# A change to a kernel

A Trainium2 kernel in Tile. Each change is traced through the code before it is run; then its result is given, and at the end why.

## The inputs

From the reference program:

~~~python
D_MODEL = 1024
BATCH = 1
SEQ = 512
DEPTH = 2
PLE_DIM = 256
ROPE_THETA = 10000.0
NORM_EPS = 1e-6
Q_BLOCK = 128
RET_WIDTH = D_MODEL // 2
RET_HEADS = 8
RET_HEAD_DIM = RET_WIDTH // RET_HEADS
RET_CHUNK = 128
S5_WIDTH = D_MODEL - RET_WIDTH
S5_GROUP = 16
S5_GROUPS = S5_WIDTH // S5_GROUP
S5_STATE = 64
EVEN_IN_WIDTH = 4 * RET_WIDTH + S5_WIDTH
MIX_WIDTH = RET_WIDTH + S5_WIDTH
DIFF_HEADS = 8
DIFF_QK_DIM = 64
DIFF_V_DIM = 2 * DIFF_QK_DIM
DIFF_QK_WIDTH = DIFF_HEADS * 2 * DIFF_QK_DIM
DIFF_WIDTH = DIFF_HEADS * DIFF_V_DIM
DIFF_IN_WIDTH = 2 * DIFF_QK_WIDTH + DIFF_WIDTH
FFN_HIDDEN = -(-8 * D_MODEL // (3 * 256)) * 256
N_EVEN = (DEPTH + 1) // 2
N_ODD = DEPTH // 2
kernel_name = "hybrid_retention_s5_diffattn_block"
_first_inputs = setup_inputs
_narrow_inputs = setup_inputs
~~~

The reference program's inputs, by name, type and shape:

~~~text
x: float32 [1, 512, 1024]
p: float32 [2, 1, 512, 256]
norm_mix: float32 [2, 1024]
norm_ffn: float32 [2, 1024]
norm_ple: float32 [2, 1024]
ret_s5_w_in: float32 [1, 1024, 2560]
ret_s5_w_out: float32 [1, 1024, 1024]
s5_lambda_re: float32 [1, 32, 64]
s5_lambda_im: float32 [1, 32, 64]
s5_b_re: float32 [1, 32, 64, 16]
s5_b_im: float32 [1, 32, 64, 16]
s5_c_re: float32 [1, 32, 16, 64]
s5_c_im: float32 [1, 32, 16, 64]
s5_d: float32 [1, 32, 16]
s5_log_step: float32 [1, 32]
s5_w_glu: float32 [1, 512, 512]
diff_w_qkv: float32 [1, 1024, 3072]
diff_w_o: float32 [1, 1024, 1024]
diff_lambda_q1: float32 [1, 64]
diff_lambda_k1: float32 [1, 64]
diff_lambda_q2: float32 [1, 64]
diff_lambda_k2: float32 [1, 64]
diff_subln: float32 [1, 128]
ffn_w_gate: float32 [2, 1024, 2816]
ffn_w_up: float32 [2, 1024, 2816]
ffn_w_down: float32 [2, 2816, 1024]
ple_w_proj: float32 [2, 256, 1024]
ple_w_gate: float32 [2, 1024, 1024]
final_norm: float32 [1024]
~~~

## The kernel

This version passes the check below.

~~~python
import math
from contextlib import ExitStack
import numpy as np
import concourse.bass as bass
from concourse import mybir
from concourse._compat import with_exitstack
F32 = mybir.dt.float32
F32R = mybir.dt.float32r
I32 = mybir.dt.int32
AF = mybir.ActivationFunctionType
ALU = mybir.AluOpType
AX = mybir.AxisListType.X
PSUM = bass.MemoryType.PSUM
DRAM = bass.MemoryType.DRAM
P = 128
D = 1024
S = 512
NT = S // P
KD = D // P
FH = 2816
NFT = FH // P
FA = 12
EPS = 1e-6
MAGIC = 12582912.0
TWO_PI = 2.0 * math.pi
INV_2PI = float(np.float32(1.0 / TWO_PI))
SIN_SCALE = 6.283185
LAMBDA_INIT = 0.8 - 0.6 * math.exp(-0.3)
NEG = -1.0e30
def _chop(x, bits):
    m, e = math.frexp(x)
    return math.ldexp(math.floor(m * 2 ** bits) / 2 ** bits, e)
C1 = _chop(TWO_PI, 11)
C2 = _chop(TWO_PI - C1, 11)
C3 = TWO_PI - C1 - C2
C23 = TWO_PI - C1
LOG2E = math.log2(math.e)
LN2A = _chop(math.log(2.0), 15)
LN2B = math.log(2.0) - LN2A
CONST0 = {}
_off = 0
for _n, _w in (("ident", 128), ("cos", 256), ("sin", 256), ("ones", 128)):
    CONST0[_n] = (_off, _w)
    _off += _w
CONST0_W = _off
CONST1 = {}
_off = 0
for _n, _w in (("gv", 32), ("go", 32), ("tri", 128), ("kvec", 17), ("offs", 34), ("nvec", 64),
               ("sgn", 1), ("eye16", 16), ("lre", 32), ("lim", 32), ("lst", 32), ("dsk", 32)):
    CONST1[_n] = (_off, _w)
    _off += _w
CONST1_W = _off
@with_exitstack
def trunk(ctx: ExitStack, tc, A, out, stop=None, tap=None):
    nc = tc.nc
    V, G, AC, PE, SP = nc.vector, nc.gpsimd, nc.scalar, nc.tensor, nc.sync
    cpool = ctx.enter_context(tc.tile_pool(name="cpool", bufs=1))
    wpool = ctx.enter_context(tc.tile_pool(name="wpool", bufs=5))
    rpool = ctx.enter_context(tc.tile_pool(name="rpool", bufs=3))
    hpool = ctx.enter_context(tc.tile_pool(name="hpool", bufs=1))
    spool = ctx.enter_context(tc.tile_pool(name="spool", bufs=3))
    psum = ctx.enter_context(tc.tile_pool(name="psum", bufs=1, space=PSUM))
    rings = {}
    def banks(**tags):
        rings.clear()
        n = 0
        for tag, w in tags.items():
            rings[tag] = [n, w, 0]
            n += w
    def f(t):
        return t.bitcast(F32)
    def bank(tag="mm"):
        r = rings[tag]
        n = f"b{(r[0] + r[2] % r[1]) // 2}"
        r[2] += 1
        return psum.tile([P, 512], F32, tag=n, name=n, bufs=2)
    def split(hi, lo, src, hi_eng=AC, lo_eng=V):
        if hi_eng is AC:
            AC.copy(out=hi, in_=src)
        else:
            hi_eng.tensor_copy(out=hi, in_=src)
        lo_eng.tensor_tensor(out=lo, in0=src, in1=f(hi), op=ALU.subtract)
    on_pool = [0]
    def wload(ap, lo_eng=V, parts=1):
        if on_pool[0] > 0:
            on_pool[0] -= 1
            lo_eng = G
        raw = rpool.tile([P, 1024], F32, tag="raw", name="raw")
        hi = wpool.tile([P, 1024], F32R, tag="whi", name="whi")
        lo = wpool.tile([P, 1024], F32R, tag="wlo", name="wlo")
        w = 1024 // parts
        for i in range(parts):
            cs = slice(i * w, (i + 1) * w)
            SP.dma_start(out=raw[:, cs], in_=ap[:, cs])
            split(hi[:, cs], lo[:, cs], raw[:, cs], lo_eng=lo_eng)
        return hi, lo
    def mm3(o, sh, sl, mh, ml, start, stop):
        PE.matmul(o, lhsT=sh, rhs=mh, start=start, stop=False)
        PE.matmul(o, lhsT=sh, rhs=ml, start=False, stop=False)
        PE.matmul(o, lhsT=sl, rhs=mh, start=False, stop=stop)
    def rsqrt_eps(dst, src, w):
        G.tensor_tensor(out=dst, in0=src, in1=mhalf[:, :w], op=ALU.pow)
    c0 = cpool.tile([P, CONST0_W], F32, name="c0")
    def k0(n):
        o, w = CONST0[n]
        return c0[:, o:o + w]
    ident = k0("ident")
    ones = k0("ones")
    cosT = k0("cos").rearrange("p (t d) -> p t d", t=NT)
    sinT = k0("sin").rearrange("p (t d) -> p t d", t=NT)
    mhalf = cpool.tile([P, 32], F32, name="mhalf")
    V.memset(mhalf, -0.5)
    hold = []
    ss = hpool.tile([P, 8, NT, 2], F32, name="ss")
    rst = hpool.tile([P, 8, NT], F32, name="rst")
    xh = hpool.tile([P, KD, S], F32R, name="xh")
    xl = hpool.tile([P, KD, S], F32R, name="xl")
    def sumsq(i, t, c):
        junk = spool.tile([P, 512], F32, tag="junk", name="junk", bufs=1)
        AC.activation(junk, hold[0][:, t, c * 512:(c + 1) * 512], AF.Square, scale=1.0 / 32.0,
                      accum_out=ss[:, i, t, c:c + 1])
    def rstd_of(i, t):
        m = spool.tile([P, 1], F32, tag="ms", name="ms")
        V.tensor_scalar(out=m, in0=ss[:, i, t, 0:1], scalar1=ss[:, i, t, 1:2], scalar2=EPS,
                        op0=ALU.add, op1=ALU.add)
        rsqrt_eps(rst[:, i, t:t + 1], m, 1)
    def open_norm(i):
        st = ExitStack()
        pool = st.enter_context(tc.tile_pool(name=f"norm{i}", bufs=1, side="left", reuse_waits="tile"))
        gain = pool.tile([P, D], F32, tag="gain", name="gain")
        SP.dma_start(out=gain, in_=A["gains"][i])
        def scaled(t):
            rstd_of(i, t)
            y = pool.tile([P, D], F32, tag="y", name="y", bufs=2)
            for c in range(2):
                cs = slice(c * 512, (c + 1) * 512)
                V.scalar_tensor_tensor(out=y[:, cs], in0=hold[0][:, t, cs], scalar=rst[:, i, t:t + 1], in1=gain[:, cs],
                                       op0=ALU.mult, op1=ALU.mult)
            return y
        def norm_t(t):
            y = scaled(t)
            for c in range(2):
                b = bank("tr")
                for j in range(4):
                    k = 4 * c + j
                    PE.transpose(out=b[:, j * P:(j + 1) * P], in_=y[:, k * P:(k + 1) * P], identity=ident)
                bv = b.rearrange("p (j n) -> p j n", j=4)
                split(xh[:, 4 * c:4 * c + 4, t * P:(t + 1) * P], xl[:, 4 * c:4 * c + 4, t * P:(t + 1) * P], bv)
        def out_t(t):
            y = scaled(t)
            SP.dma_start(out=out[t * P:(t + 1) * P, :], in_=y)
        norms.append(st)
        return norm_t if i < 5 else out_t
    norms = []
    def close_norm():
        norms.pop().close()
    def gemm_parts(xh, xl, pieces, kpp, evac, k0=0, lo_engs=(V,), last=(), ring="mm"):
        w = [wload(a, lo_engs[i % len(lo_engs)]) for i, a in enumerate(pieces)]
        wk = []
        for (hi, lo), n in zip(w, kpp):
            for j in range(n):
                wk.append((hi[:, j * 512:(j + 1) * 512], lo[:, j * 512:(j + 1) * 512]))
        n = len(wk)
        order = [k for k in range(n) if k not in last] + list(last)
        def part(t):
            b = bank(ring)
            for i, k in enumerate(order):
                mm3(b, xh[:, k0 + k, t * P:(t + 1) * P], xl[:, k0 + k, t * P:(t + 1) * P],
                    wk[k][0], wk[k][1], i == 0, i == n - 1)
            evac(t, b)
        def all_k():
            bs = [bank() for t in range(NT)]
            for k in range(n):
                for t in range(NT):
                    mm3(bs[t], xh[:, k0 + k, t * P:(t + 1) * P], xl[:, k0 + k, t * P:(t + 1) * P],
                        wk[k][0], wk[k][1], k == 0, k == n - 1)
            for t in range(NT):
                evac(t, bs[t])
        return part, all_k
    def gemm_nat(xh, xl, pieces, kpp, evac, t_outer=True, k0=0, lo_engs=(V,), last=(), ring="mm"):
        part, all_k = gemm_parts(xh, xl, pieces, kpp, evac, k0, lo_engs, last, ring)
        if t_outer:
            for t in range(NT):
                part(t)
        else:
            all_k()
    def rotary(dst, b, t, scalar, pool, bufs=2):
        t1 = pool.tile([P, 512], F32, tag="rt1", name="rt1", bufs=bufs)
        t2 = pool.tile([P, 512], F32, tag="rt2", name="rt2")
        bv = b.rearrange("p (g d) -> p g d", d=64)
        cb = cosT[:, t:t + 1, :].to_broadcast([P, 8, 64])
        s0 = sinT[:, t:t + 1, 0:32].to_broadcast([P, 8, 32])
        s1 = sinT[:, t:t + 1, 32:64].to_broadcast([P, 8, 32])
        t1v = t1.rearrange("p (g d) -> p g d", d=64)
        t2v = t2.rearrange("p (g d) -> p g d", d=64)
        V.scalar_tensor_tensor(out=t1v, in0=bv, scalar=scalar, in1=cb, op0=ALU.mult, op1=ALU.mult)
        V.scalar_tensor_tensor(out=t2v[:, :, 0:32], in0=bv[:, :, 32:64], scalar=scalar, in1=s0, op0=ALU.mult, op1=ALU.mult)
        V.scalar_tensor_tensor(out=t2v[:, :, 32:64], in0=bv[:, :, 0:32], scalar=scalar, in1=s1, op0=ALU.mult, op1=ALU.mult)
        G.tensor_tensor(out=dst, in0=t1, in1=t2, op=ALU.add)
    def residual_evac(i, c, do_sq=True, after=None):
        def ev(t, b):
            hs = hold[0][:, t, c * 512:(c + 1) * 512]
            V.tensor_tensor(out=hs, in0=b, in1=hs, op=ALU.add)
            if do_sq:
                sumsq(i, t, c)
            if after is not None:
                after(t)
        return ev
    def finish():
        ov = out.rearrange("(t p) d -> p t d", p=P)
        for t in range(NT):
            SP.dma_start(out=ov[:, t, :], in_=hold[0][:, t, :])
    dr = ctx.enter_context(tc.tile_pool(name="dr", bufs=1, space=DRAM))
    pjd = [dr.tile([NT, P, D], F32, name=f"pj{L}") for L in range(2)]
    def lazy(mk):
        parts = []
        def go(t):
            if not parts:
                parts.append(mk())
            parts[0](t)
        return [lambda t=t: go(t) for t in range(NT)]
    def ple_proj(L):
        def mk():
            ph, pl_ = wload(A["pT"][L])
            w = [wload(A["ple_proj"][L, c]) for c in range(2)]
            def part(t):
                pj = rpool.tile([P, 1024], F32, tag="raw", name="raw")
                for c in range(2):
                    b = bank()
                    for k in range(2):
                        ks = slice(k * 512 + t * P, k * 512 + (t + 1) * P)
                        ws = slice(k * 512, (k + 1) * 512)
                        mm3(b, ph[:, ks], pl_[:, ks], w[c][0][:, ws], w[c][1][:, ws], k == 0, k == 1)
                    AC.copy(out=pj[:, c * 512:(c + 1) * 512], in_=b)
                SP.dma_start(out=pjd[L][t], in_=pj)
            return part
        return lazy(mk)
    def mixer0():
        banks(mm=4, tr=2, sx=2)
        l0 = ExitStack()
        pl = l0.enter_context(tc.tile_pool(name="l0", bufs=1, side="right"))
        c1 = pl.tile([P, CONST1_W], F32, name="c1")
        def k1(n):
            o, w = CONST1[n]
            return c1[:, o:o + w]
        g0c = pl.tile([P, KD], F32, name="g0c")
        AC.copy(out=rst[:, 0, 0:1], in_=mhalf[:, 0:1])
        AC.dma_start(out=g0c, in_=A["g0c"])
        wu = []
        acc = pl.tile([P, 512], F32, tag="rt2", name="rt2")
        for pc in range(4):
            raw = rpool.tile([P, 1024], F32, tag="raw", name="raw")
            parts = 2 if pc == 0 else 1
            if parts == 1:
                SP.dma_start(out=raw, in_=A["xT"][pc])
            for j in range(2):
                k = 2 * pc + j
                rs = raw[:, j * 512:(j + 1) * 512]
                if parts == 2:
                    SP.dma_start(out=rs, in_=A["xT"][pc][:, j * 512:(j + 1) * 512])
                AC.activation(xh[:, k, :], rs, AF.Copy, scale=g0c[:, k:k + 1])
                V.scalar_tensor_tensor(out=xl[:, k, :], in0=rs, scalar=g0c[:, k:k + 1], in1=f(xh[:, k, :]),
                                       op0=ALU.mult, op1=ALU.subtract)
                if k == 0:
                    AC.activation(acc, rs, AF.Square, scale=1.0 / 32.0)
                else:
                    sq = pl.tile([P, 512], F32, tag="rt1", name="rt1", bufs=2)
                    AC.activation(sq, rs, AF.Square, scale=1.0 / 32.0)
                    G.tensor_tensor(out=acc, in0=acc, in1=sq, op=ALU.add)
            wu.append(wload(A["w_in"][4, pc], parts=parts))
            if pc == 0:
                SP.dma_start(out=c0, in_=A["const0"])
                SP.dma_start(out=c1, in_=A["const1"])
        sb0 = bank("sx")
        for t in range(NT):
            PE.matmul(sb0[:, t:t + 1], lhsT=acc[:, t * P:(t + 1) * P], rhs=ones[:, 0:1], start=True, stop=True)
        ms0 = spool.tile([P, NT], F32, tag="ms0", name="ms0", bufs=1)
        V.tensor_scalar(out=ms0, in0=sb0[:, 0:NT], scalar1=EPS, scalar2=None, op0=ALU.add)
        r0 = rst[:, 7, :]
        rsqrt_eps(r0, ms0, NT)
        rb = bank("sx")
        dg = pl.tile([P, NT, P], F32, tag="rt1", name="rt1", bufs=2)
        V.tensor_tensor(out=dg, in0=ident.unsqueeze(1).to_broadcast([P, NT, P]),
                        in1=r0.unsqueeze(2).to_broadcast([P, NT, P]), op=ALU.mult)
        PE.matmul(rb, lhsT=ones, rhs=dg.rearrange("p t x -> p (t x)"), start=True, stop=True)
        rbc = pl.tile([P, 512], F32, tag="rq", name="rq", bufs=2)
        AC.copy(out=rbc, in_=rb)
        ub = [bank() for _ in range(4)]
        for k in range(KD):
            whi, wlo = wu[k // 2]
            for ft in range(4):
                cs = slice((k % 2) * 512 + ft * P, (k % 2) * 512 + (ft + 1) * P)
                mm3(ub[ft], whi[:, cs], wlo[:, cs], xh[:, k, :], xl[:, k, :], k == 0, k == KD - 1)
        qT = pl.tile([P, 4, S], F32, name="qT")
        kT = pl.tile([P, 4, S], F32, name="kT")
        vh = pl.tile([P, NT, 512], F32R, name="vh")
        vl = pl.tile([P, NT, 512], F32R, name="vl")
        su = dr.tile([4, 8, 8, 16, 64], F32, name="su")
        sy = dr.tile([4, 8, 16, 8, 64], F32, name="sy")
        gs = pl.tile([P, NT, 512], F32, name="gs")
        def part0(c):
            return gemm_parts(xh, xl, [A["w_in"][c, i] for i in range(4)], [2] * 4,
                              lambda t, b: evs[c](t, b), lo_engs=(V, G))[0]
        parts = [part0(0)]
        s5 = ExitStack()
        sp = s5.enter_context(tc.tile_pool(name="s5", bufs=1, side="right"))
        for ft in range(4):
            uT = sp.tile([P, 8, 64], F32, tag=("Z", "X", "AT", "KK")[ft], name="uT")
            V.tensor_tensor(out=uT.rearrange("p j n -> p n j"), in0=ub[ft].rearrange("p (n j) -> p n j", j=8),
                            in1=rbc.rearrange("p (n j) -> p n j", j=8), op=ALU.mult)
            SP.dma_start(out=su[ft].rearrange("j g c n -> (g c) j n"), in_=uT)
        tsl = lambda n, w=32, bufs=1: sp.tile([P, w], F32, tag=n, name=n, bufs=bufs)
        lre, lim = k1("lre"), k1("lim")
        TT = lambda e, o, a, b, op: e.tensor_tensor(out=o, in0=a, in1=b, op=op)
        dl, a_, rd = tsl("dl"), tsl("a_"), tsl("rd")
        xs, xn, xr, xp = tsl("xs"), tsl("xn"), tsl("xr"), tsl("xp")
        xi = sp.tile([P, 32], I32, name="xi")
        def exp32(dst, src):
            V.tensor_scalar(out=xs, in0=src, scalar1=-87.0, scalar2=88.0, op0=ALU.max, op1=ALU.min)
            V.tensor_scalar(out=xn, in0=xs, scalar1=LOG2E, scalar2=None, op0=ALU.mult)
            V.tensor_scalar(out=xn, in0=xn, scalar1=MAGIC, scalar2=MAGIC, op0=ALU.add, op1=ALU.subtract)
            V.scalar_tensor_tensor(out=xr, in0=xn, scalar=-LN2A, in1=xs, op0=ALU.mult, op1=ALU.add)
            V.scalar_tensor_tensor(out=xr, in0=xn, scalar=-LN2B, in1=xr, op0=ALU.mult, op1=ALU.add)
            V.tensor_scalar(out=xp, in0=xr, scalar1=1.0 / math.factorial(8), scalar2=None, op0=ALU.mult)
            for i in range(7, 0, -1):
                V.scalar_tensor_tensor(out=xp, in0=xp, scalar=1.0 / math.factorial(i), in1=xr, op0=ALU.add, op1=ALU.mult)
            V.tensor_scalar(out=xp, in0=xp, scalar1=1.0, scalar2=None, op0=ALU.add)
            V.tensor_scalar(out=xi, in0=xn, scalar1=127.0, scalar2=8388608.0, op0=ALU.add, op1=ALU.mult)
            V.tensor_tensor(out=dst, in0=xp, in1=xi.bitcast(F32), op=ALU.mult)
        exp32(dl, k1("lst"))
        TT(V, a_, lim, dl, ALU.mult)
        TT(V, rd, lre, dl, ALU.mult)
        n1, r_ = tsl("n1"), tsl("r_")
        V.tensor_scalar(out=n1, in0=a_, scalar1=INV_2PI, scalar2=None, op0=ALU.mult)
        V.tensor_scalar(out=n1, in0=n1, scalar1=MAGIC, scalar2=MAGIC, op0=ALU.add, op1=ALU.subtract)
        V.scalar_tensor_tensor(out=r_, in0=n1, scalar=-C1, in1=a_, op0=ALU.mult, op1=ALU.add)
        V.scalar_tensor_tensor(out=r_, in0=n1, scalar=-C2, in1=r_, op0=ALU.mult, op1=ALU.add)
        V.scalar_tensor_tensor(out=r_, in0=n1, scalar=-C3, in1=r_, op0=ALU.mult, op1=ALU.add)
        bh = sp.tile([P, 32], F32R, name="bh")
        bl = tsl("bl")
        V.tensor_scalar(out=bh, in0=r_, scalar1=INV_2PI, scalar2=None, op0=ALU.mult)
        V.scalar_tensor_tensor(out=bl, in0=f(bh), scalar=-C1, in1=r_, op0=ALU.mult, op1=ALU.add)
        V.scalar_tensor_tensor(out=bl, in0=f(bh), scalar=-C23, in1=bl, op0=ALU.mult, op1=ALU.add)
        V.tensor_scalar(out=bl, in0=bl, scalar1=INV_2PI, scalar2=None, op0=ALU.mult)
        def frac(dst, tmp, eng=V):
            V.tensor_scalar(out=tmp, in0=dst, scalar1=MAGIC, scalar2=MAGIC, op0=ALU.add, op1=ALU.subtract)
            eng.tensor_tensor(out=dst, in0=dst, in1=tmp, op=ALU.subtract)
        kv = k1("kvec")
        mag = sp.tile([P, 17, 32], F32, tag="mag", name="mag")
        ph = sp.tile([P, 17, 32], F32, tag="tmp2", name="tmp2")
        tmpA = sp.tile([P, 1152], F32, tag="tmp", name="tmp")
        LM = sp.tile([P, 2, 17, 32], F32, tag="LM", name="LM")
        kvb = kv.unsqueeze(2).to_broadcast([P, 17, 32])
        def gb(x):
            return x.unsqueeze(1).to_broadcast([P, 17, 32])
        V.memset(mag[:, 0:1], 1.0)
        V.memset(mag[:, 16:17], 1.0)
        exp32(mag[:, 1], rd)
        for i in range(2, 9):
            TT(V, mag[:, i], mag[:, i // 2], mag[:, i - i // 2], ALU.mult)
        for i in range(1, 8):
            V.tensor_copy(out=mag[:, 16 - i], in_=mag[:, i])
        t17 = tmpA[:, 0:544].rearrange("p (k g) -> p k g", k=17)
        TT(G, ph, gb(f(bh)), kvb, ALU.mult)
        frac(ph, t17, G)
        TT(G, t17, gb(bl), kvb, ALU.mult)
        TT(G, ph, ph, t17, ALU.add)
        offs = k1("offs").rearrange("p (v k) -> p v k", v=2)
        for v in range(2):
            TT(G, LM[:, v], ph, offs[:, v].unsqueeze(2).to_broadcast([P, 17, 32]), ALU.add)
            frac(LM[:, v], t17, G)
        cs1 = sp.tile([P, 2, 32], F32, name="cs1")
        cst = sp.tile([P, 2, 32], F32, name="cst")
        V.tensor_copy(out=cs1[:, 1], in_=ph[:, 1])
        V.tensor_scalar(out=cs1[:, 0], in0=ph[:, 1], scalar1=0.25, scalar2=None, op0=ALU.add)
        frac(cs1, cst)
        AC.activation(LM, LM, AF.Sin, scale=SIN_SCALE)
        AC.activation(cs1, cs1, AF.Sin, scale=SIN_SCALE)
        for v in range(2):
            TT(G, LM[:, v], LM[:, v], mag, ALU.mult)
        TT(V, cs1, cs1, mag[:, 1:2, :].to_broadcast([P, 2, 32]), ALU.mult)
        num = tsl("num")
        V.tensor_scalar(out=num, in0=cs1[:, 0], scalar1=1.0, scalar2=None, op0=ALU.subtract)
        d1, d2, rden = tsl("d1"), tsl("d2"), tsl("rden")
        TT(V, d1, lre, lre, ALU.mult)
        TT(V, d2, lim, lim, ALU.mult)
        TT(V, d1, d1, d2, ALU.add)
        V.reciprocal(out=rden, in_=d1)
        cre, cim = tsl("cre"), tsl("cim")
        TT(V, cre, num, lre, ALU.mult)
        TT(V, d1, cs1[:, 1], lim, ALU.mult)
        TT(V, cre, cre, d1, ALU.add)
        TT(V, cre, cre, rden, ALU.mult)
        TT(V, cim, cs1[:, 1], lre, ALU.mult)
        TT(V, d2, num, lim, ALU.mult)
        TT(V, cim, cim, d2, ALU.subtract)
        TT(V, cim, cim, rden, ALU.mult)
        dI = sp.tile([P, 32, 16], F32, tag="dI", name="dI")[0:16]
        TT(V, dI, k1("dsk")[0:16].unsqueeze(2).to_broadcast([16, 32, 16]),
           k1("eye16")[0:16].unsqueeze(1).to_broadcast([16, 32, 16]), ALU.mult)
        Tms = [sp.tile([P, 8, P], F32, tag=f"Tm{i}", name=f"Tm{i}") for i in range(2)]
        for Tm in Tms:
            G.memset(Tm, 0.0)
        nvb = k1("nvec").unsqueeze(1).to_broadcast([P, 8, 64])
        sgn = k1("sgn")
        def s5_slice(ft):
            gsl = slice(8 * ft, 8 * ft + 8)
            Tm = Tms[ft % 2]
            U = sp.tile([P, 8, 64], F32, tag="U", name="U")
            for j in range(8):
                SP.dma_start(out=U[j * 16:(j + 1) * 16], in_=su[ft, j].rearrange("g c n -> c g n"))
            bc = sp.tile([P, 4, 128], F32, tag="bc", name="bc")
            SP.dma_start(out=bc, in_=A["s5bc"][ft])
            BA = sp.tile([P, 8, 16], F32, tag="BA", name="BA")
            BB = sp.tile([P, 8, 16], F32, tag="BB", name="BB")
            Bc = sp.tile([P, 8, 16], F32, tag="Bc", name="Bc")
            tb = sp.tile([P, 8, 16], F32, tag="tb", name="tb")
            bre, bim, cre_, cim_ = (bc[:, i].rearrange("p (g c) -> p g c", c=16) for i in range(4))
            crb = cre[:, gsl].unsqueeze(2).to_broadcast([P, 8, 16])
            cib = cim[:, gsl].unsqueeze(2).to_broadcast([P, 8, 16])
            TT(G, BA, bre, crb, ALU.mult)
            TT(G, tb, bim, cib, ALU.mult)
            TT(G, BA, BA, tb, ALU.subtract)
            TT(G, BB, bim, crb, ALU.mult)
            TT(G, tb, bre, cib, ALU.mult)
            TT(G, BB, BB, tb, ALU.add)
            G.tensor_copy(out=Bc[0:64], in_=BA[0:64])
            G.tensor_copy(out=Bc[64:128], in_=BB[64:128])
            Am = sp.tile([P, 8, P], F32, tag="Am", name="Am")
            tm = sp.tile([P, 1152], F32, tag="tmp", name="tmp")
            Av = Am.rearrange("p g (j c) -> p g j c", c=16)
            tv = tm[:, 0:1024].rearrange("p (g j c) -> p g j c", g=8, c=16)
            def cb(x, n):
                return x.unsqueeze(2).to_broadcast([P, 8, n, 16])
            def lb(v, a, n):
                return LM[:, v, a:a + n, gsl].rearrange("p k g -> p g k").unsqueeze(3).to_broadcast([P, 8, n, 16])
            TT(G, Av, cb(BA, 8), lb(0, 9, 8), ALU.mult)
            TT(G, tv, cb(BB, 8), lb(1, 9, 8), ALU.mult)
            TT(G, Am.rearrange("p g x -> p (g x)"), Am.rearrange("p g x -> p (g x)"), tm[:, 0:1024], ALU.add)
            AT = sp.tile([P, 8, P], F32, tag="AT", name="AT")
            for hf in range(2):
                b = bank("tr")
                for j in range(4):
                    PE.transpose(out=b[:, j * P:(j + 1) * P], in_=Am[:, 4 * hf + j], identity=ident)
                AC.copy(out=AT[:, 4 * hf:4 * hf + 4].rearrange("p g x -> p (g x)"), in_=b)
            W9 = sp.tile([P, 8, 144], F32, tag="W9", name="W9", bufs=2)
            tm2 = sp.tile([P, 1152], F32, tag="tmp2", name="tmp2")
            Wv = W9.rearrange("p g (k c) -> p g k c", c=16)
            t2v = tm2.rearrange("p (g k c) -> p g k c", g=8, c=16)
            TT(V, Wv, cb(cre_, 9), lb(0, 0, 9), ALU.mult)
            TT(V, t2v, cb(cim_, 9), lb(1, 0, 9), ALU.mult)
            TT(V, W9.rearrange("p g x -> p (g x)"), W9.rearrange("p g x -> p (g x)"), tm2, ALU.add)
            for hf in range(2):
                KK = sp.tile([P, 4, P], F32, tag="KK", name="KK")[0:16]
                b = bank("sx")
                for j in range(4):
                    g = 4 * hf + j
                    PE.matmul(b[0:16, j * P:(j + 1) * P], lhsT=Bc[:, g], rhs=W9[:, g, 0:128], start=True, stop=True)
                bv = b[0:16].rearrange("c (g x) -> c g x", g=4)
                V.tensor_tensor(out=KK[:, :, 0:16], in0=bv[:, :, 0:16],
                                in1=dI[:, 8 * ft + 4 * hf:8 * ft + 4 * hf + 4], op=ALU.add)
                AC.copy(out=KK[:, :, 16:128], in_=bv[:, :, 16:128])
                for j in range(8):
                    SP.dma_start(out=Tm[j * 16:(j + 1) * 16, 4 * hf:4 * hf + 4, j * 16:128], in_=KK[:, :, 0:128 - 16 * j])
            E = sp.tile([P, 2, 8, 64], F32, tag="E", name="E")
            te = sp.tile([P, 8, 64], F32, tag="T2", name="T2")
            bhb = f(bh)[:, gsl].unsqueeze(2).to_broadcast([P, 8, 64])
            blb = bl[:, gsl].unsqueeze(2).to_broadcast([P, 8, 64])
            TT(V, E[:, 1], bhb, nvb, ALU.mult)
            frac(E[:, 1], te)
            TT(V, te, blb, nvb, ALU.mult)
            TT(V, E[:, 1], E[:, 1], te, ALU.add)
            V.tensor_scalar(out=E[:, 0], in0=E[:, 1], scalar1=0.25, scalar2=None, op0=ALU.add)
            frac(E[:, 0], te)
            frac(E[:, 1], te)
            AC.activation(E[:, 0], E[:, 0], AF.Sin, scale=SIN_SCALE)
            AC.activation(E[:, 1], E[:, 1], AF.Sin, scale=sgn)
            vb = bank("sx")
            for g in range(8):
                PE.matmul(vb[:, g * 64:(g + 1) * 64], lhsT=AT[:, g], rhs=U[:, g], start=True, stop=True)
            T1 = sp.tile([P, 512], F32, tag="T1", name="T1")
            T2 = sp.tile([P, 512], F32, tag="T2", name="T2")
            Z = sp.tile([P, 512], F32, tag="Z", name="Z")
            Ec = E[:, 0].rearrange("p g n -> p (g n)")
            Es = E[:, 1].rearrange("p g n -> p (g n)")
            TT(V, T1, vb, Ec, ALU.mult)
            TT(V, T2[0:64], vb[64:128], Es[64:128], ALU.mult)
            TT(V, T2[64:128], vb[0:64], Es[0:64], ALU.mult)
            TT(V, T1, T1, T2, ALU.add)
            for g in range(8):
                ns = slice(g * 64, (g + 1) * 64)
                V.tensor_tensor_scan(out=Z[:, ns], data0=mag[:, 8, 8 * ft + g:8 * ft + g + 1].to_broadcast([P, 64]),
                                     data1=T1[:, ns], initial=0.0, op0=ALU.mult, op1=ALU.add)
            TT(V, T1, Z, Ec, ALU.mult)
            TT(V, T2[0:64], Z[64:128], Es[64:128], ALU.mult)
            TT(V, T2[64:128], Z[0:64], Es[0:64], ALU.mult)
            X = sp.tile([P, 8, 64], F32, tag="X", name="X")
            V.memset(X[:, :, 0:1], 0.0)
            T1v = T1.rearrange("p (g n) -> p g n", g=8)
            T2v = T2.rearrange("p (g n) -> p g n", g=8)
            TT(V, X[:, :, 1:64], T1v[:, :, 0:63], T2v[:, :, 0:63], ALU.subtract)
            yb = bank("sx")
            for g in range(8):
                o = yb[:, g * 64:(g + 1) * 64]
                PE.matmul(o, lhsT=Tm[:, g], rhs=U[:, g], start=True, stop=False)
                PE.matmul(o, lhsT=W9[:, g, 16:144], rhs=X[:, g], start=False, stop=True)
            Y = sp.tile([P, 8, 64], F32, tag="T1", name="T1")
            AC.activation(Y, yb.rearrange("p (g n) -> p g n", g=8), AF.Gelu_apprx_tanh)
            SP.dma_start(out=sy[ft].rearrange("i c g n -> (i c) g n"), in_=Y)
        def qk_evac(dst):
            def ev(t, b):
                q = pl.tile([P, 512], F32, tag="rq", name="rq", bufs=2)
                rotary(q, b, t, r0[:, t:t + 1], pl)
                tb = bank("tr")
                for j in range(4):
                    PE.transpose(out=tb[:, j * P:(j + 1) * P], in_=q[:, j * P:(j + 1) * P], identity=ident)
                AC.copy(out=dst[:, :, t * P:(t + 1) * P], in_=tb.rearrange("p (j n) -> p j n", j=4))
            return ev
        gv = k1("gv").rearrange("p (t e) -> p t e", t=NT)
        go = k1("go").rearrange("p (t e) -> p t e", t=NT)
        def v_evac(t, b):
            sc = spool.tile([P, 8], F32, tag="vs", name="vs")
            V.tensor_scalar(out=sc, in0=gv[:, t], scalar1=r0[:, t:t + 1], scalar2=None, op0=ALU.mult)
            vf = pl.tile([P, 512], F32, tag="rt1", name="rt1", bufs=2)
            V.tensor_tensor(out=vf.rearrange("p (e d) -> p e d", e=8), in0=b.rearrange("p (e d) -> p e d", e=8),
                            in1=sc.unsqueeze(2).to_broadcast([P, 8, 64]), op=ALU.mult)
            split(vh[:, t, :], vl[:, t, :], vf)
        def g_evac(t, b):
            AC.activation(gs[:, t, :], b, AF.Silu, scale=r0[:, t:t + 1])
        evs = [qk_evac(qT), qk_evac(kT), v_evac, g_evac]
        for c in range(4):
            s5_slice(c)
            for t in range(NT):
                parts[c](t)
            if c < 3:
                parts.append(part0(c + 1))
        rp = sp
        rt = s5
        mh, ml = xh, xl
        tri = k1("tri")
        gsv = gs.rearrange("p t (q x) -> p t q x", q=4)
        def ret_heads(hp):
            qkT = [x[:, i] for x in (rp.tile([P, 2, S], F32R, tag=n, name=n) for n in ("Am", "Tm0")) for i in range(2)]
            split(qkT[0], qkT[1], qT[:, hp])
            split(qkT[2], qkT[3], kT[:, hp])
            for e in range(2):
                hr = slice(e * 64, e * 64 + 64)
                sh = rp.tile([P, 1152], F32R, tag="W9", name="sh", bufs=2)
                sl = rp.tile([P, 1152], F32R, tag=("tmp", "tmp2")[e], name="sl")
                s3 = pl.tile([P, 2, P], F32R, tag="rq", name="rq", bufs=2)
                shl = [(sh[:, x:x + n], sl[:, x:x + n]) for x, n in ((0, 512), (512, 384), (896, 256))]
                shl.append((s3[:, 0], s3[:, 1]))
                bA, bB, bC = bank(), bank(), bank()
                dst = [bA[:, 0:512], bB[:, 0:384], bC[:, 0:256], bB[:, 384:512]]
                for kb in range(4):
                    ks = slice(kb * P, (kb + 1) * P)
                    qs = slice(kb * P, S)
                    mm3(dst[kb], qkT[2][hr, ks], qkT[3][hr, ks], qkT[0][hr, qs], qkT[1][hr, qs], True, True)
                    V.tensor_tensor(out=dst[kb][:, 0:P], in0=dst[kb][:, 0:P], in1=tri, op=ALU.mult)
                for kb in range(4):
                    split(*shl[kb], dst[kb])
                ob = bank("sx")
                vs = slice(hp * P, (hp + 1) * P)
                for kb in range(4):
                    mm3(ob[:, kb * P:], vh[:, kb, vs], vl[:, kb, vs], *shl[kb], kb == 0, kb == 3)
                AC.copy(out=qT[hr, hp, :], in_=ob[hr, :])
        def ret_norm(hp):
            b = bank("tr")
            for t in range(NT):
                PE.transpose(out=b[:, t * P:(t + 1) * P], in_=qT[:, hp, t * P:(t + 1) * P], identity=ident)
            bv = b.rearrange("p (e d) -> p e d", d=64)
            sm = lambda n: spool.tile([P, NT, 2], F32, tag=n, name=n, bufs=2)
            fl = lambda x: x.rearrange("p t e -> p (t e)")
            mu, vr, rr = sm("mu"), sm("vr"), sm("rr")
            goh = go[:, :, 2 * hp:2 * hp + 2]
            V.tensor_reduce(out=fl(mu), in_=bv, axis=AX, op=ALU.add)
            V.tensor_scalar(out=mu, in0=mu, scalar1=1.0 / 64, scalar2=None, op0=ALU.mult)
            xc = kT[:, hp, :]
            xv = xc.rearrange("p (e d) -> p e d", d=64)
            sq = pl.tile([P, 8, 64], F32, tag="rt1", name="rt1", bufs=2)
            V.tensor_tensor(out=xv, in0=bv, in1=fl(mu).unsqueeze(2).to_broadcast([P, 8, 64]), op=ALU.subtract)
            AC.activation(sq, xv, AF.Square, scale=0.125)
            V.tensor_reduce(out=fl(vr), in_=sq, axis=AX, op=ALU.add)
            V.tensor_tensor(out=vr, in0=vr, in1=goh, op=ALU.mult)
            V.tensor_tensor(out=vr, in0=vr, in1=goh, op=ALU.mult)
            V.tensor_scalar(out=vr, in0=vr, scalar1=EPS, scalar2=None, op0=ALU.add)
            rsqrt_eps(fl(rr), fl(vr), 8)
            V.tensor_tensor(out=rr, in0=rr, in1=goh, op=ALU.mult)
            V.tensor_tensor(out=xv, in0=xv, in1=fl(rr).unsqueeze(2).to_broadcast([P, 8, 64]), op=ALU.mult)
            G.tensor_tensor(out=xc.rearrange("p (t x) -> p t x", t=NT), in0=xc.rearrange("p (t x) -> p t x", t=NT),
                            in1=gsv[:, :, hp], op=ALU.mult)
            b2 = bank("tr")
            for t in range(NT):
                PE.transpose(out=b2[:, t * P:(t + 1) * P], in_=xc[:, t * P:(t + 1) * P], identity=ident)
            split(mh[:, hp], ml[:, hp], b2)
        def glu():
            yt = lambda tags, dt: [rp.tile([P, S], dt, tag=n, name="y") for n in tags]
            yg = yt(("T1", "Z", "X", "KK"), F32)
            yh = yt(("U", "bc", "T2", "mag"), F32R)
            yl = yt(("LM", "dI", "AT", "E"), F32R)
            for ft in range(4):
                for gg in range(8):
                    SP.dma_start(out=yg[ft][gg * 16:(gg + 1) * 16].rearrange("c (i n) -> c i n", i=8),
                                 in_=sy[ft, :, :, gg].rearrange("i c n -> c i n"))
                split(yh[ft], yl[ft], yg[ft])
            wg = [wload(A["w_glu"][i]) for i in range(2)]
            for ft in range(4):
                b = bank()
                for k in range(4):
                    cs = slice((k % 2) * 512 + ft * P, (k % 2) * 512 + (ft + 1) * P)
                    mm3(b, wg[k // 2][0][:, cs], wg[k // 2][1][:, cs], yh[k], yl[k], k == 0, k == 3)
                sg = pl.tile([P, 512], F32, tag="rt1", name="rt1", bufs=2)
                AC.activation(sg, b, AF.Sigmoid)
                G.tensor_tensor(out=sg, in0=sg, in1=yg[ft], op=ALU.mult)
                perm = lambda x: x.rearrange("p (n i) -> p i n", i=8)
                src = sg.rearrange("p (i n) -> p i n", i=8)
                AC.copy(out=perm(mh[:, 4 + ft]), in_=src)
                V.tensor_tensor(out=perm(ml[:, 4 + ft]), in0=src, in1=perm(f(mh[:, 4 + ft])), op=ALU.subtract)
        pf = ple_proj(0)
        for hp in range(4):
            ret_heads(hp)
            pf[hp]()
            if hp:
                ret_norm(hp - 1)
        glu()
        ret_norm(3)
        rt.close()
        hpool2 = ctx.enter_context(tc.tile_pool(name="hpool2", bufs=1, reuse_waits="tile"))
        h = hpool2.tile([P, NT, D], F32, name="h")
        hold[:] = [h]
        for t in range(NT):
            SP.dma_start(out=h[:, t, :], in_=A["xn"][t])
        nt = open_norm(0)
        for c in range(2):
            gemm_nat(mh, ml, [A["w_out"][c, i] for i in range(4)], [2] * 4, residual_evac(0, c, True, nt if c else None), last=() if c else (3,))
        l0.close()
    def mixer1():
        banks(mm=2, sc=2, tr=2, ob=2)
        st = ExitStack()
        ap = st.enter_context(tc.tile_pool(name="att", bufs=1, side="right"))
        msk = ap.tile([P, 512], F32, name="msk")
        SP.dma_start(out=msk, in_=A["amask"])
        sub = ap.tile([P, 1], F32, name="sub")
        SP.dma_start(out=sub, in_=A["subln"])
        lqk = ap.tile([P, 4, 64], F32, name="lqk")
        SP.dma_start(out=lqk, in_=A["lqk"])
        la = ap.tile([P, 2], F32, name="la")
        lam = ap.tile([P, 1], F32, name="lam")
        lt = ap.tile([P, 64], F32, name="lt")
        for i in range(2):
            V.tensor_tensor(out=lt, in0=lqk[:, 2 * i], in1=lqk[:, 2 * i + 1], op=ALU.mult)
            V.tensor_reduce(out=la[:, i:i + 1], in_=lt, axis=AX, op=ALU.add)
        AC.activation(la, la, AF.Exp)
        V.tensor_scalar(out=lam, in0=la[:, 1:2], scalar1=la[:, 0:1], scalar2=LAMBDA_INIT, op0=ALU.subtract, op1=ALU.subtract)
        on_pool[0] = 5
        qkT = ap.tile([P, 4, 4, S], F32, name="qkT")
        vn = ap.tile([P, NT, D], F32, name="vn")
        rp = st.enter_context(tc.tile_pool(name="arot", bufs=1, side="right"))
        close_norm()
        def proj(c):
            def ev(t, b):
                if c < 4:
                    q = rp.tile([P, 512], F32, tag="rq", name="rq", bufs=2)
                    rotary(q, b, t, 1.0, rp, 1)
                    tb = bank("tr")
                    for j in range(4):
                        PE.transpose(out=tb[:, j * P:(j + 1) * P], in_=q[:, j * P:(j + 1) * P], identity=ident)
                    AC.copy(out=qkT[:, c, :, t * P:(t + 1) * P], in_=tb.rearrange("p (j n) -> p j n", j=4))
                else:
                    AC.copy(out=vn[:, t, (c % 2) * 512:(c % 2) * 512 + 512], in_=b)
            return gemm_parts(xh, xl, [A["w_qkv"][c, i] for i in range(4)], [2] * 4, ev)[0]
        hst = ExitStack()
        hp_ = hst.enter_context(tc.tile_pool(name="heads", bufs=1, side="right", reuse_waits="tile"))
        def head(hd):
            hs = slice(hd * P, (hd + 1) * P)
            qk = []
            for src in (qkT[:, hd // 2, hd % 2], qkT[:, hd // 2, 2 + hd % 2]):
                hi = hp_.tile([P, S], F32R, tag="qkh", name="qkh", bufs=3)
                lo = hp_.tile([P, S], F32R, tag="qkl", name="qkl", bufs=3)
                split(hi, lo, src, lo_eng=G)
                qk.append((hi, lo))
            vv = hp_.tile([P, NT, 2, P], F32R, tag="vv", name="vv", bufs=2)
            split(vv[:, :, 0], vv[:, :, 1], vn[:, :, hs], lo_eng=G)
            on = vn[:, :, hs]
            obs = {}
            z = spool.tile([P, NT, 2], F32, tag="z", name="z", bufs=2)
            rz = spool.tile([P, NT, 2], F32, tag="rz", name="rz", bufs=2)
            mx = spool.tile([P, NT, 2], F32, tag="mx", name="mx", bufs=2)
            cc = spool.tile([P, NT], F32, tag="cc", name="cc", bufs=2)
            def unit(qb):
                n = (qb + 1) * P
                qs = slice(qb * P, n)
                Pm = hp_.tile([P, 2, n], F32, tag=f"Pm{qb}", name="Pm")
                for m in range(2):
                    ms = slice(m * 64, m * 64 + 64)
                    if m == 0 or qb > 1:
                        sb_ = bank("sc")
                    so = sb_[:, 0:n] if qb > 1 else sb_[:, m * n:(m + 1) * n]
                    mm3(so, qk[0][0][ms, qs], qk[0][1][ms, qs], qk[1][0][ms, 0:n], qk[1][1][ms, 0:n], True, True)
                    V.tensor_tensor_reduce(out=Pm[:, m], in0=so, in1=msk[:, 512 - n:512], scale=-0.125,
                                           scalar=3.0e38, op0=ALU.add, op1=ALU.min, accum_out=mx[:, qb, m:m + 1])
                for m in range(2):
                    AC.activation(Pm[:, m], Pm[:, m], AF.Exp, bias=mx[:, qb, m:m + 1], scale=-1.0,
                                  accum_out=z[:, qb, m:m + 1])
                V.reciprocal(out=rz[:, qb], in_=z[:, qb])
                V.tensor_scalar(out=cc[:, qb:qb + 1], in0=rz[:, qb, 1:2], scalar1=z[:, qb, 0:1], scalar2=lam,
                                op0=ALU.mult, op1=ALU.mult)
                V.scalar_tensor_tensor(out=Pm[:, 0], in0=Pm[:, 1], scalar=cc[:, qb:qb + 1], in1=Pm[:, 0],
                                       op0=ALU.mult, op1=ALU.add)
                tb = bank("tr")
                for kb in range(qb + 1):
                    PE.transpose(out=tb[:, kb * P:(kb + 1) * P], in_=Pm[:, 0, kb * P:(kb + 1) * P], identity=ident)
                wh = hp_.tile([P, n], F32R, tag=f"wh{qb}", name="wh")
                wl = hp_.tile([P, n], F32R, tag=f"wl{qb}", name="wl")
                split(wh, wl, tb[:, 0:n])
                if qb % 2:
                    obs[qb // 2] = bank("ob").rearrange("p (q i d) -> p q i d", q=2, i=2)
                ob = obs[qb // 2]
                for kb in range(qb + 1):
                    ks = slice(kb * P, (kb + 1) * P)
                    PE.matmul(ob[:, qb % 2], lhsT=wh[:, ks], rhs=vv[:, kb], start=kb == 0, stop=False)
                    PE.matmul(ob[:, qb % 2, 0], lhsT=wl[:, ks], rhs=vv[:, kb, 0], start=False, stop=kb == qb)
                if qb % 2 == 0:
                    AC.copy(out=on[:, qb:qb + 2], in_=ob[:, :, 1])
                    V.tensor_tensor(out=on[:, qb:qb + 2], in0=ob[:, :, 0], in1=on[:, qb:qb + 2], op=ALU.add)
            def tail():
                sq = spool.tile([P, 512], F32, tag="junk", name="junk", bufs=1)[:, 0:P]
                q2 = spool.tile([P, NT], F32, tag="q2", name="q2")
                rr = spool.tile([P, NT], F32, tag="rr4", name="rr4")
                for qb in range(NT):
                    AC.activation(sq, on[:, qb], AF.Square, scale=1.0 / math.sqrt(128.0),
                                  accum_out=q2[:, qb:qb + 1])
                V.tensor_tensor(out=q2, in0=q2, in1=rz[:, :, 0], op=ALU.mult)
                V.tensor_tensor(out=q2, in0=q2, in1=rz[:, :, 0], op=ALU.mult)
                V.tensor_scalar(out=q2, in0=q2, scalar1=EPS, scalar2=None, op0=ALU.add)
                rsqrt_eps(rr, q2, NT)
                V.scalar_tensor_tensor(out=rr, in0=rr, scalar=1.0 - LAMBDA_INIT, in1=rz[:, :, 0],
                                       op0=ALU.mult, op1=ALU.mult)
                V.tensor_tensor(out=on, in0=on,
                                in1=rr.unsqueeze(2).to_broadcast([P, NT, P]), op=ALU.mult)
                b2 = bank("tr")
                for qb in range(NT):
                    PE.transpose(out=b2[:, qb * P:(qb + 1) * P], in_=on[:, qb], identity=ident)
                if hd < 4:
                    AC.activation(qkT[:, hd // 2, hd % 2], b2, AF.Copy, scale=sub)
                else:
                    AC.activation(xh[:, hd], b2, AF.Copy, scale=sub)
                    V.scalar_tensor_tensor(out=xl[:, hd], in0=b2, scalar=sub, in1=f(xh[:, hd]),
                                           op0=ALU.mult, op1=ALU.subtract)
            return unit, tail
        def o_split():
            for hd in range(4):
                split(xh[:, hd], xl[:, hd], qkT[:, hd // 2, hd % 2], lo_eng=G)
        def wo(c, half, *ev):
            return gemm_parts(xh, xl, [A["w_o"][c, i] for i in (2 * half, 2 * half + 1)], [2] * 2,
                              residual_evac(3, c, *ev), k0=4 * half)[0]
        fill = {}
        def put(a, b, fs):
            for i, fn in enumerate(fs):
                fill.setdefault(a + i * (b - a) // len(fs), []).append(fn)
        put(0, 6, lazy(lambda: proj(1)))
        put(6, 14, lazy(lambda: proj(2)) + lazy(lambda: proj(5)))
        put(14, 21, lazy(lambda: proj(3)))
        put(21, 22, [o_split])
        put(25, 32, ple_proj(1))
        put(26, 38, lazy(lambda: wo(0, 0, False)) + lazy(lambda: wo(1, 0, False)))
        for c in (0, 4):
            part = proj(c)
            for t in range(NT):
                part(t)
        tail = None
        for u in range(32):
            with tc.high_priority(offset=60):
                if u % 4 == 0:
                    prev, (unit, tail) = tail, head(u // 4)
                unit(3 - u % 4)
                if u % 4 == 1 and prev is not None:
                    prev()
            for fn in fill.get(u, []):
                fn()
        tail()
        banks(mm=4, tr=2, ob=2)
        for u in range(32, 40):
            for fn in fill.get(u, []):
                fn()
        hst.close()
        nt = open_norm(3)
        for c in range(2):
            part = wo(c, 1, True, nt if c else None)
            for t in range(NT):
                part(t)
        st.close()
    def ffn(L, i_in, i_out):
        banks(mm=6, tr=2)
        st = ExitStack()
        fp = st.enter_context(tc.tile_pool(name=f"ffn{L}", bufs=1, side="right"))
        close_norm()
        ah = al = None
        on_pool[0] = 6
        def gu(ft):
            return bank(), bank(), [wload(A["gateup"][L, ft, i]) for i in range(2)]
        def gu_mm(w, a, b):
            for o, (whi, wlo) in zip(w[:2], w[2]):
                for k in range(KD):
                    cs = slice(k * P, (k + 1) * P)
                    mm3(o[:, a:b], whi[:, cs], wlo[:, cs], xh[:, k, a:b], xl[:, k, a:b], k == 0, k == KD - 1)
        first = [gu(0), gu(1)]
        for w in first:
            gu_mm(w, 0, 256)
        for ft in range(NFT):
            if ft in (0, FA):
                ah = fp.tile([P, FA, S], F32R, tag="ah", name="ah")
                al = fp.tile([P, FA, S], F32R, tag="al", name="al")
            if ft < 2:
                w = first[ft]
                gu_mm(w, 256, 512)
            else:
                w = gu(ft)
                gu_mm(w, 0, 512)
            gb, ub = w[:2]
            sg = fp.tile([P, 512], F32, tag="sg", name="sg", bufs=2)
            pr = fp.tile([P, 512], F32, tag="pr", name="pr", bufs=2)
            AC.activation(sg, gb, AF.Silu)
            V.tensor_tensor(out=pr, in0=ub, in1=sg, op=ALU.mult)
            fi = ft % FA
            split(ah[:, fi], al[:, fi], pr)
            if ft in (FA - 1, NFT - 1):
                half = 0 if ft == FA - 1 else 1
                prs = range(6) if half == 0 else range(6, 11)
                nt = open_norm(i_out) if half else None
                for c in range(2):
                    gemm_nat(ah, al, [A["down"][L, c, i] for i in prs], [2] * len(prs),
                             residual_evac(i_out, c, half == 1, nt if c else None), t_outer=(half == 1 and c == 1))
        st.close()
    def ple(L, i_in, i_out):
        st = ExitStack()
        pp = st.enter_context(tc.tile_pool(name=f"ple{L}", bufs=1, side="right"))
        on_pool[0] = 5
        pj = pp.tile([P, NT, D], F32, name="pj")
        for t in range(NT):
            SP.dma_start(out=pj[:, t, :], in_=pjd[L][t])
        close_norm()
        nt = open_norm(i_out)
        for c in range(2):
            def ev(t, b, c=c):
                cs = slice(c * 512, (c + 1) * 512)
                sg = pp.tile([P, 512], F32, tag="sg", name="sg", bufs=3)
                AC.activation(sg, b, AF.Sigmoid)
                V.tensor_tensor(out=sg, in0=sg, in1=pj[:, t, cs], op=ALU.mult)
                V.tensor_tensor(out=hold[0][:, t, cs], in0=hold[0][:, t, cs], in1=sg, op=ALU.add)
                sumsq(i_out, t, c)
                if c:
                    nt(t)
            gemm_nat(xh, xl, [A["ple_gate"][L, c, i] for i in range(4)], [2] * 4, ev)
        st.close()
    for name, fn in (("mix0", mixer0), ("ffn0", lambda: ffn(0, 0, 1)), ("ple0", lambda: ple(0, 1, 2)),
                     ("mix1", mixer1), ("ffn1", lambda: ffn(1, 3, 4)), ("ple1", lambda: ple(1, 4, 5))):
        fn()
        if stop == name:
            finish()
            break
    close_norm()
def _chunks(w, n):
    k, c = w.shape
    r = w.reshape(k // P // 2, 2, P, c // n, n)
    return r.transpose(3, 0, 2, 1, 4).reshape(c // n, k // P // 2, P, 2 * n)
def _ft(w):
    return w.reshape(KD, P, NFT, P).transpose(2, 1, 0, 3).reshape(NFT, P, KD * P)
def _constants():
    f32 = np.float32
    d = 64
    inv = (f32(10000.0) ** (-np.arange(0, d, 2, dtype=f32) / f32(d))).astype(f32)
    ang = (np.arange(S, dtype=f32)[:, None] * inv[None, :]).astype(f32).astype(np.float64)
    cos = np.concatenate([np.cos(ang), np.cos(ang)], 1)
    sin = np.concatenate([-np.sin(ang), np.sin(ang)], 1)
    tok = lambda a: a.reshape(NT, P, -1).transpose(1, 0, 2).reshape(P, -1)
    c0 = np.zeros((P, CONST0_W), f32)
    c1 = np.zeros((P, CONST1_W), f32)
    def put(c, tab, n, a):
        o, w = tab[n]
        c[:, o:o + w] = a
    put(c0, CONST0, "ident", np.eye(P))
    put(c0, CONST0, "cos", tok(cos))
    put(c0, CONST0, "sin", tok(sin))
    put(c0, CONST0, "ones", 1.0)
    gamma = 1.0 - 2.0 ** (-5.0 - np.arange(8))
    e = np.arange(S)[:, None] - 256.0
    put(c1, CONST1, "gv", tok(gamma[None, :] ** (-e)))
    put(c1, CONST1, "go", tok(0.125 * gamma[None, :] ** e))
    put(c1, CONST1, "tri", np.triu(np.ones((P, P))))
    put(c1, CONST1, "kvec", np.concatenate([np.arange(9), np.arange(7, -1, -1)]))
    offs = np.zeros((2, 2, 17))
    offs[0, 0, :9], offs[1, 0, :9] = 0.25, 0.5
    offs[0, 1, :9], offs[1, 1, :9] = 0.5, 0.75
    offs[0, 0, 9:], offs[1, 0, 9:] = 0.25, 0.0
    offs[0, 1, 9:], offs[1, 1, 9:] = 0.5, 0.25
    put(c1, CONST1, "offs", np.repeat(offs.reshape(2, 34), 64, 0))
    put(c1, CONST1, "nvec", 8.0 * np.arange(64))
    put(c1, CONST1, "sgn", np.repeat([[-SIN_SCALE], [SIN_SCALE]], 64, 0))
    put(c1, CONST1, "eye16", np.vstack([np.eye(16)] * 8))
    q, k = np.arange(P)[:, None], np.arange(P)[None, :]
    amask = np.zeros((P, 512), f32)
    amask[:, 384:] = np.where(k <= q, 0.0, NEG)
    return c0, c1, amask
def prepare(inp):
    f32 = np.float32
    g = {k: np.asarray(v, dtype=f32) for k, v in inp.items()}
    c0, c1, amask = _constants()
    def put(n, a):
        o, w = CONST1[n]
        c1[:, o:o + w] = a
    dup = lambda a: np.concatenate([a, a], 0)
    put("lre", dup(g["s5_lambda_re"][0].T))
    put("lim", dup(g["s5_lambda_im"][0].T))
    put("lst", np.broadcast_to(g["s5_log_step"][0], (P, 32)))
    put("dsk", np.tile(g["s5_d"][0].T, (8, 1)))
    x = g["x"][0]
    A = {"const0": c0, "const1": c1, "amask": amask}
    A["g0c"] = g["norm_mix"][0].reshape(KD, P).T
    A["xT"] = _chunks(x.T, S)[0]
    A["xn"] = x.reshape(NT, P, D)
    A["pT"] = np.stack([_chunks(g["p"][i, 0].T, S)[0, 0] for i in range(2)])
    rows = [g["norm_ffn"][0], g["norm_ple"][0], g["norm_mix"][1], g["norm_ffn"][1], g["norm_ple"][1], g["final_norm"]]
    A["gains"] = np.stack([np.broadcast_to(r, (P, D)) for r in rows])
    A["w_in"] = _chunks(g["ret_s5_w_in"][0], 512)
    bt = lambda a: dup(a.transpose(1, 0, 2)).reshape(P, 4, 128).transpose(1, 0, 2)
    ct = lambda a: dup(a.transpose(2, 0, 1)).reshape(P, 4, 128).transpose(1, 0, 2)
    A["s5bc"] = np.stack([bt(g["s5_b_re"][0]), bt(g["s5_b_im"][0]), ct(g["s5_c_re"][0]), ct(g["s5_c_im"][0])], 2)
    A["w_glu"] = _chunks(g["s5_w_glu"][0], 512)[0]
    A["w_out"] = _chunks(g["ret_s5_w_out"][0], 512)
    wq = g["diff_w_qkv"][0]
    cols = [wq[:, o + 256 * i:o + 256 * (i + 1)] for i in range(4) for o in (0, D)] + [wq[:, 2 * D:]]
    A["w_qkv"] = _chunks(np.concatenate(cols, 1), 512)
    A["w_o"] = _chunks(g["diff_w_o"][0], 512)
    A["subln"] = g["diff_subln"][0].reshape(P, 1)
    lqk = np.stack([g["diff_lambda_q1"][0], g["diff_lambda_k1"][0], g["diff_lambda_q2"][0], g["diff_lambda_k2"][0]])
    A["lqk"] = np.broadcast_to(lqk, (P, 4, 64))
    A["gateup"] = np.stack([np.stack([_ft(g["ffn_w_gate"][i]), _ft(g["ffn_w_up"][i])], 1) for i in range(2)])
    A["down"] = np.stack([_chunks(g["ffn_w_down"][i], 512) for i in range(2)])
    A["ple_gate"] = np.stack([_chunks(g["ple_w_gate"][i], 512) for i in range(2)])
    A["ple_proj"] = np.stack([_chunks(g["ple_w_proj"][i], 512)[:, 0] for i in range(2)])
    return {k: np.ascontiguousarray(v, dtype=f32) for k, v in A.items()}
def kernel(**inputs):
    import concourse.bacc as bacc
    import concourse.tile as tile
    from concourse.bass_utils import run_bass_kernel_spmd
    A = prepare(inputs)
    nc = bacc.Bacc("TRN2", target_bir_lowering=False, num_devices=1)
    aps = {n: nc.dram_tensor(f"in_{n}_dram", a.shape, F32, kind="ExternalInput").ap() for n, a in A.items()}
    out = nc.dram_tensor("out_0_dram", (S, D), F32, kind="ExternalOutput").ap()
    with tile.TileContext(nc, schedule_with_timeline_sim=True) as tc:
        trunk(tc, aps, out)
    r = run_bass_kernel_spmd(nc, [{f"in_{n}_dram": a for n, a in A.items()}], core_ids=[0])
    return np.asarray(r.results[0]["out_0_dram"]).reshape(1, S, D)
~~~

## The check

Each version is built for the chip and then run in the instruction-level simulator with its race detector on. The run must end, and the outputs must be finite and agree with the reference within bounds. A version can fail by a data race, a semaphore race, a deadlock, NaN or inf, wrong values, a read of memory that it has not written, or a refusal by the build. The simulator fills memory that was never written with NaN and refuses most reads of bytes that still belong to an earlier tile. Tile gives a tile its slot at its first write; tiles of one tag take their slots in the order in which the code first writes them, while other ready work may be reordered; a deadlock over slots is found when the kernel is built.

## Change 1, to the kernel above

~~~diff
--- before.py
+++ after.py
@@ -530,9 +530,9 @@
         evs = [qk_evac(qT), qk_evac(kT), v_evac, g_evac]
         for c in range(4):
             s5_slice(c)
-            for t in range(NT):
-                parts[c](t)
             if c < 3:
+                for t in range(NT):
+                    parts[c](t)
                 parts.append(part0(c + 1))
         rp = sp
         rt = s5
@@ -616,14 +616,21 @@
                 src = sg.rearrange("p (i n) -> p i n", i=8)
                 AC.copy(out=perm(mh[:, 4 + ft]), in_=src)
                 V.tensor_tensor(out=perm(ml[:, 4 + ft]), in0=src, in1=perm(f(mh[:, 4 + ft])), op=ALU.subtract)
-        pf = ple_proj(0)
-        for hp in range(4):
-            ret_heads(hp)
-            pf[hp]()
-            if hp:
-                ret_norm(hp - 1)
+        ret_heads(0)
+        parts[3](0)
+        parts[3](1)
+        ret_heads(1)
+        parts[3](2)
+        parts[3](3)
+        ret_norm(0)
+        ret_heads(2)
+        ret_norm(1)
         glu()
+        ret_heads(3)
+        ret_norm(2)
         ret_norm(3)
+        for fn in ple_proj(0):
+            fn()
         rt.close()
         hpool2 = ctx.enter_context(tc.tile_pool(name="hpool2", bufs=1, reuse_waits="tile"))
         h = hpool2.tile([P, NT, D], F32, name="h")
~~~

### Trace

1. Hunks in order.
   - Hunk 1: in the loop over `c`, the calls `parts[c](t)` move under `if c < 3:`. `parts[3]` (the gate GEMM) is not called there. Touched: `xh`/`xl`, `whi`/`wlo` (5 slots), `raw`, the `mm` ring, `gs`.
   - Hunk 2a: `pf = ple_proj(0)` and the `hp` loop go. The order becomes `ret_heads(0)`, gate t=0,1, `ret_heads(1)`, gate t=2,3, `ret_norm(0)`, `ret_heads(2)`, `ret_norm(1)`, `glu()`, `ret_heads(3)`, `ret_norm(2)`, `ret_norm(3)`.
   - Hunk 2b: `ple_proj(0)` runs whole before `rt.close()`. Touched: `raw`, `whi`/`wlo`, `mm`, DRAM tile `pjd[0]`.

2. Hunk 1, names. `parts = [part0(0)]` replaces the earlier integer `parts` of the load loop. The trips are:
   - c=0: `parts[0]` runs, `part0(1)` is appended.
   - c=1: `parts[1]` runs, `part0(2)` is appended.
   - c=2: `parts[2]` runs, `part0(3)` is appended, and the length is 4.
   - c=3: only `s5_slice(3)`.

   Thus `parts[3]` exists when it is called after the loop. Its evacuation is `evs[c]` with `c` the argument of `part0`, so it stays `g_evac`. No late binding.

3. Is the operand of the gate GEMM still intact when it runs? It reads `xh[:, k0 + k, t * P:(t + 1) * P]` for k=0..7, and `mh, ml = xh, xl` makes the mixer output share those bytes. The writers of `mh` are `split(mh[:, hp], ml[:, hp], b2)` in `ret_norm` and, in `glu`, `AC.copy(out=perm(mh[:, 4 + ft]), in_=src)` with its `ml` partner. If either came before a `parts[3](t)`, the gate would be computed from mixer output. The new order has `parts[3](0..1)` after `ret_heads(0)` and `parts[3](2..3)` after `ret_heads(1)`. The first `ret_norm(0)` comes after `parts[3](3)`, and `glu()` later still. `ret_heads` writes `qkT`, `sh`, `sl`, `s3`, PSUM and `qT[hr, hp, :]`, and none of these is `xh`. The later writes are write-after-read on the same tile, which Tile orders. Closed by `parts[3](3)` standing directly before `ret_norm(0)`.

4. `gs` before its reader. `g_evac` writes `gs[:, t, :]`; `ret_norm` reads `in1=gsv[:, :, hp]`, all four t at once. All four t are written by `parts[3](0..3)` before `ret_norm(0)`. The scale `r0[:, t:t + 1]` is `rst[:, 7, :]`; `rstd_of(i, t)` uses i up to 5, so column 7 stays. No unwritten read.

5. Weight slots. `part0(3)` loads 4 pairs into `whi`/`wlo` with 5 slots, held until `parts[3](3)`.
   - What else takes a slot meanwhile? `s5_slice(3)` and `ret_heads(0..1)` call no `wload`. `ple_proj(0)` used to be in this area but is now at the end.
   - `glu` asks for 2: the first finds the fifth slot, the second waits for `part0(3)`'s first pair, freed by `parts[3](3)`, which does not depend on `glu`.
   - `ple_proj(0)` asks for 3: it waits at most for `part0(3)` and `glu` weights, all of whose readers come earlier.
   - Then `w_out` asks for 4 and waits for earlier ones only.

   No waiting edge points forward. In the old order 3 PLE pairs plus 2 GLU pairs made exactly 5, so the new order is less tight.

6. `raw`, 3 slots. `ple_proj(0)` loads three `raw` tiles, each released by its split, and then each `part(t)` writes a `pj` tile that its store to `pjd[0][t]` releases. `raw` of `w_out` follows. The stores need nothing later, so no cycle.

7. PSUM ring. `banks(mm=4, tr=2, sx=2)` gives `mm` names b0,b0,b1,b1 cyclically, `tr` b2, `sx` b3, each with 2 slots. `ret_heads` holds three `mm` tiles at once. Could the changed count of `bank()` calls put three on one name?
   - Any three successive indices modulo 4 are 0,1,2 (b0,b0,b1), 1,2,3 (b0,b1,b1), 2,3,0 (b1,b1,b0) or 3,0,1 (b1,b0,b0); at most two share a name.
   - Counter by hand: `ub` 4 plus parts 0..2 12 gives 16, so `ret_heads(0)` takes 0,1,2 then 3,0,1; the gate takes 2 and 3; `ret_heads(1)` starts at 0 again.
   - `ret_heads(2)` starts at 0 after gate t=2,3, and `glu` at 2 with four single banks; `ret_heads(3)` starts at 2: 2,3,0 then 1,2,3.

   Each bank is released by its own evacuation before a later one needs it. Two tiles never share a bank, and the accumulation groups inside a bank are unchanged.

8. `glu()` now precedes `ret_heads(3)`. Do their `rp` tags meet? `glu` uses T1, Z, X, KK, U, bc, T2, mag, LM, dI, AT, E. `ret_heads` uses Am, Tm0, W9, tmp, tmp2. They are disjoint. In the other direction, `glu` takes over `mag`, `LM`, `dI`, whose last readers are in `s5_slice(3)`, already written out. The retention code does not read them. The `pl` tags `rt1` (2 slots: `sg`, `sq`) and `rq` (`s3`) are each short-lived and taken in code order.

9. Does `ret_norm(hp)` still follow `ret_heads(hp)`? Order: heads 0, heads 1, norm 0, heads 2, norm 1, glu, heads 3, norm 2, norm 3. `ret_norm` reads `qT[:, hp, ...]` (written by both e of `ret_heads(hp)`) and overwrites `kT[:, hp, :]`, whose only reader is `split(qkT[2], qkT[3], kT[:, hp])` of the same hp. All four run once, and `mh` 0..3 and 4..7 are complete before `w_out`. The small tags `mu`, `vr`, `rr` have 2 slots, so norms 2 and 3 back to back do not block.

10. `ple_proj(0)` at the end. `lazy` returns four functions with `t=t`; the first builds the weights, and each writes `pjd[0][t]`. All four run, and `ple(0)` reads `pjd[L][t]` later through the tracked DRAM tile. It touches no `xh` and no tile of `s5`, so `rt.close()` right after it leaves nothing of it dangling. The `mm` ring is still the one of `mixer0`.

11. Engine rules. No new instruction form appears: GpSimd still gets SBUF operands only (`sg`, `xc`, `gs`), and matmul outputs stay in PSUM. The Trainium skill's PSUM page says a `first_mm` matmul clears a whole bank's bits on the quadrants it writes. The moved gate matmuls use a bank of their own, so no open group is cleared. Table loads for `Silu` beside other functions are placed by the compiler back end, per the ScalarE page, and cost only time.

12. Weighing. No fault was met. The riskiest moved access is the gate GEMM's read of `xh` close to the writes through `mh`; it is closed by `parts[3](2)` and `parts[3](3)` standing before `ret_norm(0)` and `glu()`. Slots, banks and DRAM order close too. The forecast is that the version passes with the same values.

Verdict before the run: it passes the check (chance of passing: 93 in 100).

### Result

The version passed the check.

## Why change 1 passed

A near version read memory that it had not written, or went out of bounds:

~~~text
RuntimeError: Attempt to read data for sbuf tensor gs_288 (id: 45) accessed memory that's partially uninitialized
~~~

From that version to this one:

~~~diff
--- before.py
+++ after.py
@@ -617,11 +617,19 @@
                 AC.copy(out=perm(mh[:, 4 + ft]), in_=src)
                 V.tensor_tensor(out=perm(ml[:, 4 + ft]), in0=src, in1=perm(f(mh[:, 4 + ft])), op=ALU.subtract)
-        for hp in range(4):
-            ret_heads(hp)
-            parts[3](hp)
-            if hp:
-                ret_norm(hp - 1)
+        ret_heads(0)
+        parts[3](0)
+        parts[3](1)
+        ret_heads(1)
+        parts[3](2)
+        parts[3](3)
+        ret_norm(0)
+        ret_heads(2)
+        ret_norm(1)
         glu()
+        ret_heads(3)
+        ret_norm(2)
         ret_norm(3)
+        for fn in ple_proj(0):
+            fn()
         rt.close()
         hpool2 = ctx.enter_context(tc.tile_pool(name="hpool2", bufs=1, reuse_waits="tile"))
~~~

`ret_norm(hp)` multiplies by `in1=gsv[:, :, hp]`, a slice of `gs` across all four t. `g_evac` fills one t per call of `parts[3](t)`. `mh, ml = xh, xl` also makes each `ret_norm` overwrite one k block that every gate part reads.

The near version ran `ret_heads(hp)`, `parts[3](hp)`, `if hp: ret_norm(hp - 1)`. At hp=1, `ret_norm(0)` came after `parts[3](0)` and `parts[3](1)` only, so t=2 and t=3 of `gs` were unwritten. The message names `gs_288` as "partially uninitialized", which fits that read. Tile keeps dependent accesses to one tile in the order in which the code issues them, so it cannot move a later write ahead of this read.

The passing version places `parts[3](2)` and `parts[3](3)` before `ret_norm(0)`, and so before `glu()` too. Both risks close: `gs` is full, and `xh` is whole when the gate reads it.

Not run: with `gs` filled some other way, the near order would compute gate parts 2 and 3 from an `xh` whose block 0 held `ret_norm(0)` output. It also never called `ple_proj(0)`, leaving `pjd[0]` unwritten for `ple`.

The rule comes from the code and the message: every byte of an elementwise read like this one must have an earlier write to that tile.

On a chip. No chip run of this version is shown, and a pass in the simulator leaves that open.

The trace in hindsight. The forecast was right. Steps 3 and 4 decided it: step 4 sets the read of all four t against the four calls before `ret_norm(0)`, and step 3 closes the sharing of `xh` with `mh`. The near run confirms the first as the place that breaks. The recount of step 7 agrees: 4 + 12 = 16, heads 0 start at 0, gate takes 2 and 3, heads 3 start at 2. The pass settles the slot and bank doubts of steps 5 to 8 for this build in the simulator. The deciding steps 3 and 4 hold. The remark in step 5 that the new order is less tight is not borne out by that step's own counts: four gate pairs and two GLU pairs make 6 for 5 slots, against the 5 it counts for the old order. Its finding that no wait points forward holds. None rested on left-out lines.

To carry over. When a GEMM's parts are spread among later steps, check that every part is issued before the first reader that spans all parts, and that each part is issued before the first later write, through an alias too, to the bytes that it reads.
